# A change to a kernel

A Trainium2 kernel in Tile for eight cores. Each change is traced through the code before it is run; then its result is given, and at the end why.

## The inputs

From the reference program:

~~~python
D_MODEL = 1024
BATCH = 1
SEQ = 512
DEPTH = 1
HEAD_DIM = 64
H_FOX = 8
H_DSA = 8
W_FOX = H_FOX * HEAD_DIM
W_DSA = H_DSA * HEAD_DIM
MIX_WIDTH = W_FOX + W_DSA
H_IDX = 8
D_IDX = 64
TOPK_MAX = 256
Q_BLOCK = 128
EPS = 1e-6
IN_WIDTHS = (
    W_FOX, W_FOX, W_FOX,
    H_FOX,
    W_FOX,
    W_DSA, W_DSA, W_DSA,
    H_IDX * D_IDX,
    D_IDX,
    H_IDX,
    W_DSA,
)
N_IN = sum(IN_WIDTHS)
IN_SPLITS = tuple(int(v) for v in np.cumsum(IN_WIDTHS)[:-1])
kernel_name = "hybrid_fox_dsa_adaln_block"
_drawn_inputs = setup_float32
def setup_float32(seed: int = 0) -> dict:
    key = jax.random.key(0)
    ks = jax.random.split(key, 10)
    f32 = jnp.float32
    x = jax.random.normal(ks[0], (BATCH, SEQ, D_MODEL), f32)
    c = jax.random.normal(ks[1], (BATCH, D_MODEL), f32)
    w_mod = jax.random.normal(ks[2], (DEPTH, D_MODEL, 3 * D_MODEL), f32) * (0.5 * D_MODEL ** -0.5)
    b_mod = jax.random.normal(ks[3], (DEPTH, 3 * D_MODEL), f32) * 0.02
    norm_gain = 1.0 + 0.05 * jax.random.normal(ks[4], (DEPTH, D_MODEL), f32)
    w_in = jax.random.normal(ks[5], (DEPTH, D_MODEL, N_IN), f32) * (D_MODEL ** -0.5)
    b_forget = jax.random.normal(ks[6], (DEPTH, H_FOX), f32) * 0.1
    w_out = jax.random.normal(ks[7], (DEPTH, MIX_WIDTH, D_MODEL), f32) * (MIX_WIDTH ** -0.5)
    final_gain = 1.0 + 0.05 * jax.random.normal(ks[8], (D_MODEL,), f32)
    return {"x": x, "c": c, "w_mod": w_mod, "b_mod": b_mod, "norm_gain": norm_gain,
            "w_in": w_in, "b_forget": b_forget, "w_out": w_out, "final_gain": final_gain}
def setup_float32(seed=0):
    import zlib
    import numpy as np
    out = dict(_drawn_inputs(seed))
    spreads = {}
    factors = {'b_mod': 3.366, 'norm_gain': 2.771, 'b_forget': 8.0}
    for name, (base, spread) in spreads.items():
        noise = np.random.default_rng([zlib.crc32(name.encode()), seed]).standard_normal(out[name].shape)
        drawn = base * np.exp(spread * noise) if base else spread * noise
        out[name] = __import__('jax').numpy.asarray(drawn.astype(out[name].dtype))
    for name, factor in factors.items():
        out[name] = (out[name] * factor).astype(out[name].dtype)
    return out
def setup_inputs():
    return {k: jnp.asarray(v).astype(jnp.bfloat16) for k, v in setup_float32(0).items()}
~~~

## The kernel

This version passes the check below. Lines that stand in the diff are not repeated here, as marked.

~~~python
import numpy as np
import ml_dtypes
import concourse.bass as bass
from concourse import mybir
from concourse.masks import make_identity
bf = mybir.dt.bfloat16
f32 = mybir.dt.float32
AF = mybir.ActivationFunctionType
OP = mybir.AluOpType
AX = mybir.AxisListType
EIGHT = ("core_a", "core_b", "hbm")
GROUPS = [list(range(8))]
NEG = -1.0e30
FLOOR = -1.0e29
def input_shard_spec():
    return {
        "x": (None, EIGHT, None),
        "w_mod": (None, None, EIGHT),
        "w_out": (None, EIGHT, None),
    }
O_QA, O_KA, O_VA, O_F, O_GA = 0, 512, 1024, 1536, 1544
O_QB, O_KB, O_VB, O_QI, O_KI, O_WI, O_GB = 2056, 2568, 3080, 3592, 4104, 4168, 4176
def _tables():
    p = np.arange(128)
    ident = np.eye(128, dtype=np.float32)
    swap = np.zeros((128, 128), np.float32)
    swap[p, (p + 64) % 128] = 1.0
    pair = ident + swap
    sel = np.zeros((128, 2, 4, 8, 16), np.float32)
    for lane in p:
        r = lane % 64
        sel[lane, lane // 64, r // 16, :, r % 16] = 1.0
    causal = np.where(p[None, :] > p[:, None], NEG, 0.0).astype(np.float32)
    i2 = np.zeros((128, 64), np.float32)
    i2[p, p % 64] = 1.0
    bft = np.concatenate([ident, sel.reshape(128, 1024), causal, i2], axis=1).astype(ml_dtypes.bfloat16)
    tri = (p[:, None] <= p[None, :]).astype(np.float32)
    tm0 = np.concatenate([tri, np.ones((128, 384), np.float32)], axis=1)
    lanes = np.arange(128)
    r = lanes % 64
    col = np.arange(256)
    smat = (256 * (lanes // 64)[:, None] + col[None, :]).astype(np.float32)
    trow = np.stack([64 * (r // 8) + 8 * c + (r % 8) for c in range(8)], axis=1).astype(np.float32)
    e3 = np.zeros((128, 128), np.float32)
    e3[2, :] = 1.0
    expo = np.zeros((128, 64), np.float32)
    expo[:, 0:2], expo[:, 2] = 0.5, -0.5
    ft = np.concatenate([swap, pair, tm0, smat, i2, e3, pair], axis=1)
    slope = 2.0 ** (-(np.arange(8) + 1.0))
    al = np.zeros((2, 128 + 512), np.float32)
    al[:, :128] = np.repeat(slope, 16)[None, :]
    s = np.arange(512)
    al[0, 128:] = 256 * (s // 256)
    al[1, 128:] = s % 256
# ... lines 55 to 60 stand in the diff
    d_bft = nc.inline_tensor(bft_np, "t_bf")
    d_ft = nc.inline_tensor(ft_np, "t_f")
    d_tr = nc.inline_tensor(trow_np, "t_row")
    d_al = nc.inline_tensor(al_np, "t_al")
    out = outs[0][0]
    E = mybir.EngineType
    with tc.tile_pool(name="sb", bufs=1) as sb, tc.tile_pool(
        name="ps", bufs=1, space=bass.MemoryType.PSUM
    ) as ps, tc.manual_schedule():
        def mm_ps(dtype=f32, shape=(128, 512), tag="mm", bufs=2, name="mm"):
            return ps.tile(list(shape), dtype, tag=tag, bufs=bufs, name=name)
        def crit(name, dtype=f32):
            return mm_ps(dtype, tag="c", bufs=1, name=name)
        def big(name):
            return mm_ps(tag="big", bufs=4, name=name)
        def sbt(shape, dtype, name, **kw):
            return sb.tile(list(shape), dtype, name=name, **kw)
        wi = ins["w_in"][0].rearrange("(k p) n -> p k n", p=128)
        Wq = sbt([128, 8, 136], bf, "Wq")
        Wa = sbt([128, 8, 128], bf, "Wa")
# ... lines 81 to 100 stand in the diff
        nc.vector.memset(one2[:], 1.0)
        dum = sbt([1, 1], f32, "dum")
# ... lines 103 to 121 stand in the diff
            (recv,) = cc.sems
            inc = cc.remote_dma_broadcast_einops(dst, src, remote_sem=recv, **{kind: pat}, **kw)
            cc.wait_inc(recv, inc, acquire=[dst])
            cm.__exit__(None, None, None)
        gather = send
        sq = sbt([128, 512], bf, "sq")
        ssq = sbt([128, 1], f32, "ssq")
        nc.scalar.activation(sq[:], xo[:], AF.Square, accum_out=ssq[:])
        ptr = mm_ps(bf, name="ptr")
        for j in range(4):
            nc.tensor.transpose(ptr[:, 128 * j : 128 * j + 128], xo[:, 128 * j : 128 * j + 128], ident[:])
        xto = sbt([128, 8, 64], bf, "xto")
        nc.vector.tensor_copy(
            xto[:].rearrange("p (h j) t -> p j h t", h=2),
            ptr[:].rearrange("p (j h t) -> p j h t", j=4, h=2),
# ... lines 137 to 150 stand in the diff
        pss = mm_ps(name="pss")
# ... lines 152 to 161 stand in the diff
        Rf = RfA[:].rearrange("p r t -> p (r t)")
        pm = crit("pmod")
        for j in range(3):
            for k in range(8):
# ... lines 166 to 179 stand in the diff
        btab = sbt([128, 1216], bf, "btab")
        sel, causal, i2 = btab[:, 0:1024], btab[:, 1024:1152], btab[:, 1152:1216]
        wo = sbt([128, 1024], bf, "wo")
        fg = sbt([128, 512], bf, "fg")
        al = sbt([2, 640], bf, "al")
        bfg = sbt([128, 1], bf, "bfg")
        def hold(cell, src):
            nc.vector.tensor_copy(cell, src)
        hold(Wq[0:1, 0, 128:129], mod[0:1, 0:1])
        nc.sync.dma_start(out=Wq[:, :, 128:136], in_=wi[:, :, O_WI : O_WI + 8])
        load_w(Wa[:, :, 0:64], O_QA)
        load_w(Wa[:, :, 64:128], O_KA)
        nc.sync.dma_start(out=smat, in_=d_ft[:, 768:1024])
        nc.sync.dma_start(out=trow[:], in_=d_tr[:, bass.ds(pid, 1)])
# ... lines 194 to 205 stand in the diff
        WH = sbt([128, 8, 136], bf, "WH")
        WL = sbt([128, 8, 136], bf, "WL")
        bias = sbt([2, 136], f32, "bias")
        inv2 = sbt([2, 512], f32, "inv2")
        p1 = crit("p1")
        def bias_rows(dst, w, n):
            pb_ = mm_ps(name="pbias")
# ... lines 213 to 218 stand in the diff
                WL[:, k, 0:128], Wq[:, k, 0:128], am[:, k : k + 1], WH[:, k, 0:128], OP.mult, OP.subtract
            )
# ... lines 221 to 235 stand in the diff
            invo[:].rearrange("o (a j) -> o a j", j=8),
            inv2[:].rearrange("o (a s j) -> o s a j", s=8, j=8)[:, bass.ds(pidp, 1)].rearrange("o s a j -> o (s a) j"),
        )
        xTo = sbt([128, 8, 64], bf, "xTo")
        nc.gpsimd.tensor_copy(
            xTo[:].rearrange("p k (a j) -> p a k j", j=8),
            xT[:].rearrange("p a (k s j) -> p s a k j", s=8, j=8)[:, bass.ds(pidp, 1)].rearrange(
                "p o a k j -> p (o a) k j"
            ),
        )
        aw = sbt([128, 8, 8], f32, "aw")
# ... lines 247 to 253 stand in the diff
            return ap.rearrange("d (a s j) -> d a s j", s=8, a=8)
        qi = sbt([64, 512], f32, "qi")
# ... lines 256 to 284 stand in the diff
        bias_rows(bias[:, 128:136], Wq[:, :, 128:136], 8)
        pw = mm_ps(name="pw")
        for e in range(2):
            o = pw[64 * e : 64 * e + 64, 0:4]
            for k in range(8):
                nc.tensor.matmul(o, xTo[:, k, :], WH[:, k, 128 + e : 136 : 2], start=k == 0, stop=False)
                nc.tensor.matmul(o, xTo[:, k, :], WL[:, k, 128 + e : 136 : 2], start=False, stop=False)
# ... lines 292 to 325 stand in the diff
                nc.vector.tensor_scalar(rel[:, p_, :], tiles[p_][:], 0.0, None, OP.max)
            for f in range(2):
                nc.tensor.matmul(
# ... lines 329 to 339 stand in the diff
            for k in range(8):
                nc.tensor.matmul(t[:], ws[:, k, c0 : c0 + 128], xR[:, k, :], start=False, stop=k == 7)
            return t
        def s_t2():
            p2 = proj(was, wab, 0, "p2")
            qa = sbt([64, 512], bf, "qa")
            nc.scalar.mul(qa[:], p2[0:64, :], 0.125)
# ... lines 347 to 357 stand in the diff
            for t4 in range(4):
                pv = mm_ps(name="pv")
                for k in range(8):
                    nc.tensor.matmul(
                        pv[:, 0:129], xR[:, k, 128 * t4 : 128 * t4 + 128], S["wvs"][:, k, :], start=k == 0, stop=False
                    )
                nc.tensor.matmul(pv[:, 0:129], one2[:, 0:128], wvb[:], start=False, stop=True)
                nc.scalar.copy(fl[:, t4 : t4 + 1], pv[:, 128:129])
                nc.scalar.copy(va[:, t4, :], pv[:, 0:64])
                nc.scalar.copy(vb[:, t4, :], pv[:, 64:128])
            S.update(va=va, vb=vb, fl=fl)
        def s_f():
            bff = sbt([128, 1], f32, "bff")
            nc.gpsimd.tensor_copy(bff[:], bfg[:])
            z = sbt([128, 4], f32, "z")
            nc.gpsimd.tensor_scalar(z[:], S["fl"][:], bff[:], None, OP.add)
            nlf = sbt([128, 4], f32, "nlf")
            az = sbt([128, 4], f32, "az")
            nc.scalar.activation(az[:], z[:], AF.Abs)
            nc.scalar.activation(az[:], az[:], AF.Exp, scale=-1.0)
            nc.scalar.activation(az[:], az[:], AF.Ln, bias=1.0)
            rz = sbt([128, 4], f32, "rz")
            nc.scalar.activation(rz[:], z[:], AF.Relu, scale=-1.0)
            nc.gpsimd.tensor_tensor(nlf[:], az[:], rz[:], OP.add)
            S["nlf"] = nlf
        def s_cum():
            pcu = mm_ps(name="pcu")
            for i in range(4):
                n = 512 - 128 * i
                nc.tensor.matmul(
                    pcu[:, 128 * i : 512], S["nlf"][:, i : i + 1].broadcast_to([128, 128]), tm0[:, 0:n],
                    start=i == 0, stop=i == 3,
                )
            bcu = sbt([128, 512], f32, "bcu")
# ... lines 392 to 399 stand in the diff
                s_ = big("fs")
                nc.tensor.matmul(s_[:, 0:n], S["qa"][:, 128 * b : 128 * b + 128], S["ka"][:, 0:n], start=True, stop=False)
                nc.tensor.matmul(s_[:, n - 128 : n], ident[:], causal, start=False, stop=True)
                S["fs", b] = s_
        def s_fox1(b):
            n = 128 * (b + 1)
            lg = sbt([128, 512], f32, "lg", bufs=2)
            nm = sbt([128, 1], f32, "nm", bufs=2)
            nc.vector.tensor_tensor_reduce(lg[:, 0:n], S["fs", b][:, 0:n], S["bcu"][:, 0:n], 1.0, NEG, OP.add, OP.max, nm[:])
            nmn = sbt([128, 1], f32, "nmn", bufs=2)
            nc.scalar.mul(nmn[:], nm[:], -1.0)
            pb = sbt([128, 512], bf, "pb", bufs=2)
            rs = sbt([128, 1], f32, "rs", bufs=2)
            nc.scalar.activation(pb[:, 0:n], lg[:, 0:n], AF.Exp, bias=nmn[:], accum_out=rs[:])
            S["fx", b] = pb, rs
        def s_fox2(b):
            n = 128 * (b + 1)
            pb, rs = S["fx", b]
            rc = sbt([128, 1], f32, "rc", bufs=2)
            nc.vector.reciprocal(rc[:], rs[:])
            dg = sbt([128, 128], bf, "dg", bufs=2)
            nc.scalar.activation(dg[:], ident[:], AF.Copy, scale=rc[:])
            pt = mm_ps(name="pt")
            for j in range(b + 1):
                nc.tensor.matmul(
                    pt[:, 128 * j : 128 * j + 128], pb[:, 128 * j : 128 * j + 128], dg[:], start=True, stop=True
                )
            nc.scalar.copy(
                S["ptA"][:, 0 : b + 1, 128 * b : 128 * b + 128], pt[:, 0:n].rearrange("p (j q) -> p j q", q=128)
            )
        def s_pya():
            pya = mm_ps(name="pya")
            for j in range(4):
                nc.tensor.matmul(
                    pya[64:128, 128 * j : 512], S["va"][:, j, :], S["ptA"][:, j, 128 * j : 512], start=j == 0, stop=j == 3
                )
            ye = sbt([128, 512], f32, "ye")
            nc.scalar.copy(ye[64:128], pya[64:128, :])
            ya = sbt([128, 512], bf, "ya")
            nc.gpsimd.tensor_tensor(by_owner(ya[64:128]), nat(ye[64:128]), nat(S["sga"][64:128]), OP.mult)
            yao = sbt([128, 8, 64], bf, "yao")
            gather(yao[64:128], ya[64:128].rearrange("d (s r) -> d s r", s=8), "H d S r -> S d H r", "rearrange", "ya")
            S["yao"] = yao
        def s_yag():
            yag = sbt([128, 4, 64], bf, "yag")
# ... lines 445 to 478 stand in the diff
            nc.scalar.copy(sgg[64:128], S["sgbo"][64:128, 1::2, :])
            S["sgg"] = sgg
        qz = sbt([64, 16 + 1024], bf, "qz")
        def s_t3():
# ... lines 483 to 501 stand in the diff
                for j in range(4):
                    nc.tensor.matmul(
                        pg[:, 128 * j : 128 * j + 128], gb16[:, 4 * h + j : 4 * h + j + 1].broadcast_to([128, 128]), ident[:],
                        start=True, stop=True,
                    )
                gr = sbt([128, 512], bf, "gr", bufs=2)
                nc.scalar.copy(gr[:], pg[:])
                nc.gpsimd.tensor_tensor(woS[:, 512 * h : 512 * h + 512], gr[:], wo[:, 512 * h : 512 * h + 512], OP.mult)
            woA = sbt([128, 8, 1024], bf, "woA")
            gather(woA[:], woS[:], "R p f -> S p R f", "repeat", "wo")
            S["woA"] = woA
        dl = []
        def s_dl():
            for b in range(4):
                n = 128 * (b + 1)
                t = big("dl")
                nc.tensor.matmul(t[:, 0:n], al[:, 0:128], al[:, 128 : 128 + n], start=True, stop=False)
                for e in range(2):
                    for p_ in range(4):
                        h = 2 * p_ + e
                        c0 = 16 + (h * 4 + b) * 32 - 16 * e
                        nc.tensor.matmul(
                            t[32 * p_ : 32 * p_ + 32, 0:n], qz[:, c0 : c0 + 32], S["kbA"][:, h, 0:n],
# ... lines 525 to 546 stand in the diff
        cur = sc
        for i in range(16):
            nc.vector.max(vals[:, 8 * i : 8 * i + 8], cur[:])
            if i < 15:
                nc.vector.match_replace(wk[:], vals[:, 8 * i : 8 * i + 8], cur[:], 2 * NEG)
                cur = wk
# ... lines 553 to 558 stand in the diff
        thr = sbt([128, 1], f32, "thr")
        nc.vector.tensor_reduce(thr[:], mg[:], AX.X, OP.min)
# ... lines 561 to 567 stand in the diff
            s0, s1 = sel[:, 128 * b : 128 * b + 128], sel[:, 512 + 128 * b : 640 + 128 * b]
# ... lines 569 to 630 stand in the diff
~~~

## The check

Each version is built for the chip and then run in the instruction-level simulator with its race detector on. The run must end, and the outputs must be finite and agree with the reference within bounds. A version can fail by a data race, a semaphore race, a deadlock, NaN or inf, wrong values, a read of memory that it has not written, or a refusal by the build. The simulator fills memory that was never written with NaN and refuses most reads of bytes that still belong to an earlier tile. Tile gives a tile its slot at its first write; tiles of one tag take their slots in the order in which the code first writes them, while other ready work may be reordered; a deadlock over slots is found when the kernel is built.

## Change 1, to the kernel above

~~~diff
--- before.py
+++ after.py
@@ -55,6 +55,8 @@
     return bft, ft.astype(np.float32), trow, al.astype(ml_dtypes.bfloat16)
 WARM = 8
 WARM2 = 3
+WARM3 = 8
+XR1 = 5
 def kernel(tc, ins, outs):
     nc = tc.nc
     bft_np, ft_np, trow_np, al_np = _tables()
@@ -81,20 +83,21 @@
         Wv = sbt([128, 8, 129], bf, "Wv")
         Wb = sbt([128, 8, 256], bf, "Wb")
         xo = sbt([128, 512], bf, "xo")
+        stc = sbt([8, 128], bf, "stc")
+        st = sbt([32, 128], bf, "st")
+        wm = sbt([128, 8, 384], bf, "wm")
         nc.sync.dma_start(out=xo[0:64, :], in_=ins["x"][0][:, 0:512])
         nc.scalar.dma_start(out=xo[64:128, :], in_=ins["x"][0][:, 512:1024])
-        st = sbt([40, 128], bf, "st")
-        nc.sync.dma_start(out=st[0:8, :], in_=ins["c"][0].rearrange("(k p) -> k p", p=128))
-        wm = sbt([128, 8, 384], bf, "wm")
-        nc.scalar.dma_start(out=wm[:], in_=ins["w_mod"][0].rearrange("(k p) n -> p k n", p=128))
-        nc.sync.dma_start(out=st[8:16, :], in_=ins["norm_gain"][0].rearrange("(k p) -> k p", p=128))
-        nc.sync.dma_start(out=st[16:40, :], in_=ins["b_mod"][0].rearrange("(k p) -> k p", p=128))
+        nc.sync.dma_start(out=wm[:], in_=ins["w_mod"][0].rearrange("(k p) n -> p k n", p=128))
+        nc.scalar.dma_start(out=stc[:], in_=ins["c"][0].rearrange("(k p) -> k p", p=128))
         nc.scalar.dma_start(out=Wq[:, :, 64:128], in_=wi[:, :, O_KI : O_KI + 64])
         pid = nc.sync.partition_id()
         pidp = nc.gpsimd.partition_id()
         def load_w(dst, off, n=64):
             nc.sync.dma_start(out=dst, in_=wi[:, :, bass.ds(pid * n + off, n)])
         load_w(Wq[:, :, 0:64], O_QI)
+        nc.scalar.dma_start(out=st[0:8, :], in_=ins["norm_gain"][0].rearrange("(k p) -> k p", p=128))
+        nc.scalar.dma_start(out=st[8:32, :], in_=ins["b_mod"][0].rearrange("(k p) -> k p", p=128))
         zz = sbt([128, 512], bf, "zz")
         nc.vector.memset(zz[:], 0.0)
         one2 = sbt([2, 512], bf, "one2")
@@ -103,19 +106,24 @@
         nc.scalar.activation(dum[:], zz[0:1, 0:1], AF.Tanh)
         ident = sbt([128, 128], bf, "ident")
         make_identity(nc, ident[:])
-        expo = sbt([64, 1], f32, "expo")
-        nc.gpsimd.memset(expo[:], -0.5)
+        expo = sbt([64, 2], f32, "expo")
+        nc.gpsimd.memset(expo[:, 0:1], -0.5)
+        nc.gpsimd.memset(expo[:, 1:2], 0.5)
         half = sbt([128, 1], f32, "half")
         nc.gpsimd.memset(half[:], -0.5)
         i2f = sbt([128, 64], f32, "i2f")
         nc.vector.tensor_tensor(i2f[:], ident[:, 0:64], ident[:, 64:128], OP.add)
-        pair = sbt([128, 128], f32, "pair")
-        for u in range(2):
-            nc.vector.tensor_copy(pair[:, 64 * u : 64 * u + 64], i2f[:])
+        idf = ident[:].rearrange("k (c m) -> k m c", c=4)
+        i4 = sbt([128, 32], f32, "i4")
+        nc.vector.tensor_reduce(i4[:], idf, AX.X, OP.add)
+        pair = sbt([128, 2, 32], f32, "pair")
+        nc.vector.tensor_copy(pair[:], i4[:].unsqueeze(1).broadcast_to([128, 2, 32]))
+        perm = sbt([128, 2, 2, 32], bf, "perm")
+        nc.vector.tensor_copy(perm[:], ident[:].rearrange("k (h b r) -> k b h r", h=2, b=2))
         po = ps.tile([128, 512], f32, tag="o", bufs=1, name="po")
-        def warm(n):
+        def warm(n, t):
             for _ in range(n):
-                nc.tensor.matmul(po[:], zz[:, 0:128], zz[:], start=True, stop=True)
+                nc.tensor.matmul(t[:], zz[:, 0:128], zz[:], start=True, stop=True)
         def send(dst, src, pat, kind, stream, **kw):
             cm = tc.collective(replica_groups=GROUPS, shared_outs=[dst], sems=1, stream=stream)
             cc = cm.__enter__()
@@ -137,14 +145,14 @@
         )
         xT = sbt([128, 8, 512], bf, "xT")
         gather(xT[:], xto[:].rearrange("p k t -> p (k t)"), "R p f -> S p R f", "repeat", "x")
-        pst = mm_ps(bf, name="pst")
-        nc.tensor.transpose(pst[:, 0:40], st[:], ident[0:40, 0:40])
-        stT = sbt([128, 40], f32, "stT")
-        nc.vector.tensor_copy(stT[:], pst[:, 0:40])
+        psc_ = mm_ps(bf, name="psc_")
+        nc.tensor.transpose(psc_[:, 0:8], stc[:], ident[0:8, 0:8])
+        cT = sbt([128, 8], f32, "cT")
+        nc.vector.tensor_copy(cT[:], psc_[:, 0:8])
         th = sbt([128, 8], f32, "th")
-        nc.scalar.activation(th[:], stT[:, 0:8], AF.Tanh, scale=0.5)
+        nc.scalar.activation(th[:], cT[:], AF.Tanh, scale=0.5)
         caf = sbt([128, 8], f32, "caf")
-        nc.vector.scalar_tensor_tensor(caf[:], th[:], 1.0, stT[:, 0:8], OP.add, OP.mult)
+        nc.vector.scalar_tensor_tensor(caf[:], th[:], 1.0, cT[:], OP.add, OP.mult)
         ca = sbt([128, 8, 2], bf, "ca")
         nc.vector.tensor_copy(ca[:, :, 0], caf[:])
         nc.vector.tensor_tensor(ca[:, :, 1], caf[:], ca[:, :, 0], OP.subtract)
@@ -152,10 +160,13 @@
         nc.tensor.matmul(pss[0:64, 0:1], i2f[:], ssq[:], start=True, stop=True)
         ms = sbt([64, 1], f32, "ms")
         nc.vector.tensor_scalar(ms[:], pss[0:64, 0:1], 1.0 / 1024, 1e-6, OP.mult, OP.add)
-        rst = sbt([64, 1], f32, "rst")
-        nc.gpsimd.tensor_tensor(rst[:], ms[:], expo[:], OP.pow)
+        st2 = sbt([64, 2], f32, "st2")
+        nc.gpsimd.tensor_tensor(st2[:], ms[:].broadcast_to([64, 2]), expo[:], OP.pow)
+        mod = sbt([128, 4], f32, "mod")
+        nc.vector.memset(mod[:], 0.0)
+        nc.vector.tensor_copy(mod[0:64, 3:4], st2[:, 1:2])
         pso = mm_ps(name="pso")
-        nc.tensor.matmul(pso[:, 0:64], rst[:].broadcast_to([64, 128]), i2f[0:64, :], start=True, stop=True)
+        nc.tensor.matmul(pso[:, 0:64], st2[:, 0:1].broadcast_to([64, 128]), i2f[0:64, :], start=True, stop=True)
         sto = sbt([128, 64], f32, "sto")
         nc.vector.tensor_copy(sto[:], pso[:, 0:64])
         RfA = sbt([128, 8, 64], f32, "RfA")
@@ -166,14 +177,17 @@
                 nc.tensor.matmul(
                     pm[:, 2 * j : 2 * j + 2], wm[:, k, 128 * j : 128 * j + 128], ca[:, k, :], start=k == 0, stop=k == 7
                 )
-        mod = sbt([128, 3], f32, "mod")
-        nc.vector.tensor_reduce(mod[:], pm[:, 0:6].rearrange("p (j l) -> p j l", l=2), AX.X, OP.add)
-        modA = sbt([128, 8, 3], f32, "modA")
+        nc.vector.tensor_reduce(mod[:, 0:3], pm[:, 0:6].rearrange("p (j l) -> p j l", l=2), AX.X, OP.add)
+        modA = sbt([128, 8, 4], f32, "modA")
         gather(modA[:], mod[:], "R p f -> S p R f", "repeat", "m")
         gather(RfA[:], sto[:], "R p t -> S p R t", "repeat", "st")
-        modf = modA[:].rearrange("p r j -> p (r j)")
+        pst = mm_ps(bf, name="pst")
+        nc.tensor.transpose(pst[:, 0:32], st[:], ident[0:32, 0:32])
+        stT = sbt([128, 32], f32, "stT")
+        nc.vector.tensor_copy(stT[:], pst[:, 0:32])
+        mod3 = modA[:, :, 0:3]
         opb = sbt([128, 8], f32, "opb")
-        nc.vector.tensor_scalar(opb[:], stT[:, 24:32], 1.0, None, OP.add)
+        nc.vector.tensor_scalar(opb[:], stT[:, 16:24], 1.0, None, OP.add)
         ftab = sbt([128, 128 + 512 + 256], f32, "ftab")
         swap, tm0, smat = ftab[:, 0:128], ftab[:, 128:640], ftab[:, 640:896]
         trow = sbt([128, 1], f32, "trow")
@@ -194,12 +208,16 @@
         load_w(Wv[:, :, 0:64], O_VA)
         load_w(Wv[:, :, 64:128], O_VB)
         load_w(Wv[:, :, 128:129], O_F, n=1)
-        warm(WARM)
+        for i, o in enumerate([O_KB, O_GB, O_QB, O_GA]):
+            load_w(Wb[:, :, 64 * i : 64 * i + 64], o)
+        warm(WARM, po)
+        modc = sbt([128, 24], f32, "modc")
+        nc.vector.tensor_scalar(modc[:].rearrange("p (r j) -> p r j", j=3), mod3, 0.5, None, OP.mult)
         am = sbt([128, 8], f32, "am")
-        nc.vector.scalar_tensor_tensor(am[:], modf[:, 8:16], 0.5, opb[:], OP.mult, OP.add)
-        nc.vector.tensor_tensor(am[:], am[:], stT[:, 8:16], OP.mult)
+        nc.vector.tensor_tensor(am[:], modc[:, 8:16], opb[:], OP.add)
+        nc.vector.tensor_tensor(am[:], am[:], stT[:, 0:8], OP.mult)
         sh = sbt([128, 8], f32, "sh")
-        nc.vector.scalar_tensor_tensor(sh[:], modf[:, 0:8], 0.5, stT[:, 16:24], OP.mult, OP.add)
+        nc.vector.tensor_tensor(sh[:], modc[:, 0:8], stT[:, 8:16], OP.add)
         shl = sbt([128, 8, 2], bf, "shl")
         nc.vector.tensor_copy(shl[:, :, 0], sh[:])
         nc.vector.tensor_tensor(shl[:, :, 1], sh[:], shl[:, :, 0], OP.subtract)
@@ -213,6 +231,11 @@
             for k in range(8):
                 nc.tensor.matmul(pb_[0:2, 0:n], shl[:, k, :], w[:, k, :], start=k == 0, stop=k == 7)
             nc.scalar.copy(dst, pb_[0:2, 0:n])
+        pinv = mm_ps(name="pinv")
+        for r in range(8):
+            nc.tensor.matmul(
+                pinv[0:2, 64 * r : 64 * r + 64], modA[0:64, r, 3:4].broadcast_to([64, 2]), i2f[0:64, :], start=True, stop=True
+            )
         for k in range(8):
             nc.scalar.activation(WH[:, k, 0:128], Wq[:, k, 0:128], AF.Copy, scale=am[:, k : k + 1])
             nc.vector.scalar_tensor_tensor(
@@ -221,15 +244,28 @@
             xk = xT[:, :, 64 * k : 64 * k + 64]
             nc.tensor.matmul(p1[:], WH[:, k, 0:128], xk, start=k == 0, stop=False)
             nc.tensor.matmul(p1[:], WL[:, k, 0:128], xk, start=False, stop=False)
-            if k == 3:
-                nc.vector.reciprocal(inv2[:], Rf[0:2, :])
-            if k == 4:
-                bias_rows(bias[:, 0:128], Wq[:, :, 0:128], 128)
+            if k == 5:
+                pb_ = mm_ps(name="pbias")
+                for kk in range(8):
+                    nc.tensor.matmul(pb_[0:2, 0:128], shl[:, kk, :], Wq[:, kk, 0:128], start=kk == 0, stop=kk == 7)
+        nc.scalar.copy(bias[:, 0:128], pb_[0:2, 0:128])
+        nc.vector.tensor_copy(inv2[:], pinv[0:2, :])
         nc.tensor.matmul(p1[:], bias[:, 0:128], inv2[:], start=False, stop=True)
-        def scaled_w(w, n, name):
+        Rb = sbt([128, 512], bf, "Rb")
+        nc.scalar.copy(Rb[:], Rf)
+        xR = sbt([128, 8, 512], bf, "xR")
+        def make_xR(k):
+            nc.vector.tensor_tensor(
+                xR[:, k, :].rearrange("p (r t) -> p r t", r=8), xT[:, :, 64 * k : 64 * k + 64],
+                Rb[:].rearrange("p (r t) -> p r t", r=8), OP.mult,
+            )
+        def scaled_w(w, n, name, act):
             ws = sbt([128, 8, n], bf, name)
             for k in range(8):
-                nc.vector.tensor_scalar(ws[:, k, :], w[:, k, :], am[:, k : k + 1], None, OP.mult)
+                if act:
+                    nc.scalar.activation(ws[:, k, :], w[:, k, :], AF.Copy, scale=am[:, k : k + 1])
+                else:
+                    nc.vector.tensor_scalar(ws[:, k, :], w[:, k, :], am[:, k : k + 1], None, OP.mult)
             return ws
         invo = sbt([2, 64], f32, "invo")
         nc.gpsimd.tensor_copy(
@@ -247,7 +283,9 @@
         nc.vector.tensor_tensor(aw[:], Wq[:, :, 128:136], am[:].unsqueeze(2).broadcast_to([128, 8, 8]), OP.mult)
         nc.vector.tensor_copy(WH[:, :, 128:136], aw[:])
         nc.vector.tensor_tensor(WL[:, :, 128:136], aw[:], WH[:, :, 128:136], OP.subtract)
-        was = scaled_w(Wa, 128, "was")
+        for k in range(XR1):
+            make_xR(k)
+        was = scaled_w(Wa, 128, "was", True)
         def by_owner(ap):
             return ap.rearrange("d (s a j) -> d a s j", s=8, a=8)
         def nat(ap):
@@ -256,29 +294,21 @@
         nc.vector.tensor_copy(by_owner(qi[:])[:, 0:4], nat(p1[0:64, :])[:, 0:4])
         nc.scalar.copy(by_owner(qi[:])[:, 4:8], nat(p1[0:64, :])[:, 4:8])
         qio = sbt([128, 8, 64], f32, "qio")
-        for u in range(2):
-            gather(
-                qio[64 * u : 64 * u + 64], qi[:].rearrange("d (s r) -> d s r", s=8), "H d S r -> S d H r", "rearrange",
-                "qi%d" % u,
-            )
+        gather(qio[64:128], qi[:].rearrange("d (s r) -> d s r", s=8), "H d S r -> S d H r", "rearrange", "qi")
         ki = sbt([128, 512], f32, "ki")
         nc.vector.tensor_tensor(ki[64:128, :], p1[64:128, :], Rf[64:128, :], OP.mult)
         nc.scalar.copy(ki[0:64, :], ki[64:128, :])
-        Rb = sbt([128, 512], bf, "Rb")
-        nc.scalar.copy(Rb[:], Rf)
-        hold(Wb[0:1, 0, 0:1], qi[0:1, 0:1])
-        for i, o in enumerate([O_KB, O_GB, O_QB, O_GA]):
-            load_w(Wb[:, :, 64 * i : 64 * i + 64], o)
+        hold(wo[0:1, 0:1], qi[0:1, 0:1])
         nc.sync.dma_start(out=wo[:], in_=ins["w_out"][0])
         nc.sync.dma_start(out=tm0, in_=d_ft[:, 256:768])
         nc.sync.dma_start(out=bfg[:], in_=ins["b_forget"][:, bass.ds(pid, 1)].broadcast_to([128, 1]))
         nc.sync.dma_start(out=btab[:], in_=d_bft[:, 128:1344])
         nc.sync.dma_start(out=al[:], in_=d_al[:, :])
         nc.sync.dma_start(out=swap, in_=d_ft[:, 0:128])
-        for h in range(2):
+        for q in range(4):
             nc.sync.dma_start(
-                out=fg[64 * h : 64 * h + 64, :],
-                in_=ins["final_gain"][None, 512 * h : 512 * h + 512].broadcast_to([64, 512]),
+                out=fg[32 * q : 32 * q + 32, :],
+                in_=ins["final_gain"][None, 512 * (q % 2) : 512 * (q % 2) + 512].broadcast_to([32, 512]),
             )
         xr = sbt([128, 512], bf, "xr")
         gather(xr[:], xo[:], "R (h S j) f -> S (h R j) f", "rearrange", "xr", sizes=dict(h=2, j=8))
@@ -292,34 +322,37 @@
             nc.tensor.matmul(o, invo[:], bias[:, 128 + e : 136 : 2], start=False, stop=True)
         wab = sbt([2, 128], bf, "wab")
         bias_rows(wab[:], Wa, 128)
-        warm(WARM2)
+        wvb = sbt([2, 129], bf, "wvb")
+        bias_rows(wvb[:], Wv, 129)
+        wbb = sbt([2, 256], bf, "wbb")
+        bias_rows(wbb[:], Wb, 256)
+        warm(WARM2, po)
         wown = sbt([128, 4], f32, "wown")
         nc.vector.tensor_copy(wown[:], pw[:, 0:4])
         Wd = sbt([128, 4, 64], f32, "Wd")
         for p_ in range(4):
             nc.vector.tensor_scalar(Wd[:, p_, :], i2f[:], wown[:, p_ : p_ + 1], None, OP.mult)
-        xR = sbt([128, 8, 512], bf, "xR")
-        def make_xR(k):
-            nc.vector.tensor_tensor(
-                xR[:, k, :].rearrange("p (r t) -> p r t", r=8), xT[:, :, 64 * k : 64 * k + 64],
-                Rb[:].rearrange("p (r t) -> p r t", r=8), OP.mult,
-            )
         mk0 = sbt([128, 256], f32, "mk0")
         nc.vector.tensor_scalar(mk0[:], smat, trow[:], NEG, OP.is_gt, OP.mult)
         mk = sbt([128, 256], f32, "mk")
         nc.vector.scalar_tensor_tensor(mk[:], smat, -1e-20, mk0[:], OP.mult, OP.add)
-        for k in range(4):
+        for k in range(XR1, 8):
             make_xR(k)
+        S = {}
+        S["wvs"] = scaled_w(Wv, 129, "wvs", False)
+        S["wbs"] = scaled_w(Wb, 256, "wbs", True)
+        S["wbb"] = wbb
+        nc.vector.tensor_copy(qio[0:64, 0:4, :], qio[64:128, 0:4, :])
         rel = sbt([128, 4, 512], f32, "rel")
         psc = crit("psc")
         tiles = {}
-        for p_ in (0, 2, 1, 3):
+        for p_ in (2, 0, 3, 1):
             t = tiles[p_] = big("sc")
             u = slice(64 * (p_ // 2), 64 * (p_ // 2) + 64)
             nc.tensor.matmul(
                 t[:], qio[u, 2 * p_ : 2 * p_ + 2, :].rearrange("d h r -> d (h r)"), ki[u, :], start=True, stop=True
             )
-        for i, p_ in enumerate((0, 2, 1, 3)):
+        for i, p_ in enumerate((2, 0, 3, 1)):
             if p_ < 2:
                 nc.scalar.activation(rel[:, p_, :], tiles[p_][:], AF.Relu)
             else:
@@ -329,11 +362,8 @@
                     psc[64 * f : 64 * f + 64, 0:256], Wd[:, p_, :], rel[:, p_, 256 * f : 256 * f + 256],
                     start=i == 0, stop=i == 3,
                 )
-        for k in range(4, 8):
-            make_xR(k)
         sc = sbt([128, 256], f32, "sc")
         nc.vector.tensor_tensor(sc[:], psc[:, 0:256], mk[:], OP.add)
-        S = {}
         def proj(ws, b_, c0, name):
             t = mm_ps(name=name)
             nc.tensor.matmul(t[:], b_[:, c0 : c0 + 128], one2[:], start=True, stop=False)
@@ -347,11 +377,7 @@
             ka = sbt([64, 512], bf, "ka")
             nc.scalar.copy(ka[:], p2[64:128, :])
             S.update(qa=qa, ka=ka)
-        def s_wv():
-            S["wvs"] = scaled_w(Wv, 129, "wvs")
         def s_v():
-            wvb = sbt([2, 129], bf, "wvb")
-            bias_rows(wvb[:], Wv, 129)
             va = sbt([128, 4, 64], bf, "va")
             vb = sbt([128, 4, 64], bf, "vb")
             fl = sbt([128, 4], f32, "fl")
@@ -392,8 +418,6 @@
             nc.scalar.copy(bcu[:], pcu[:])
             S["bcu"] = bcu
             S["ptA"] = sbt([128, 4, 512], bf, "ptA")
-        def s_wb():
-            S["wbs"] = scaled_w(Wb, 256, "wbs")
         def s_foxl():
             for b in range(4):
                 n = 128 * (b + 1)
@@ -445,34 +469,35 @@
             nc.scalar.copy(yag[0:64], S["yao"][64:128, 0::2, :])
             nc.scalar.copy(yag[64:128], S["yao"][64:128, 1::2, :])
             S["yag"] = yag
-        def silu(p, dst, permute):
+        def silu1(p, name):
+            t1 = sbt([128, 512], f32, "sl_t" + name)
+            t2 = sbt([128, 512], f32, "sl_g" + name)
+            nc.scalar.mul(t2[64:128], p[64:128], 0.5)
+            return t1, t2
+        def silu2(t, dst, permute):
+            t1, t2 = t
             u = slice(64, 128)
-            t1 = sbt([128, 512], f32, "sl_t", bufs=2)
-            t2 = sbt([128, 512], f32, "sl_g", bufs=2)
-            nc.scalar.activation(t1[u], p[u], AF.Tanh, scale=0.5)
-            nc.scalar.copy(t2[u], p[u])
-            nc.scalar.activation(t1[u], t1[u], AF.Copy, scale=0.5, bias=0.5)
+            nc.scalar.activation(t1[u], t2[u], AF.Tanh)
             a, b, c = dst[u], t1[u], t2[u]
             if permute:
                 a, b, c = by_owner(a), nat(b), nat(c)
-            nc.gpsimd.tensor_tensor(a, b, c, OP.mult)
-        def s_wbb():
-            wbb = sbt([2, 256], bf, "wbb")
-            bias_rows(wbb[:], Wb, 256)
-            S["wbb"] = wbb
+            nc.gpsimd.scalar_tensor_tensor(a, b, 1.0, c, OP.add, OP.mult)
         def s_t4():
             p4 = proj(S["wbs"], S["wbb"], 0, "p4")
             kb = sbt([64, 512], bf, "kb")
             nc.scalar.copy(kb[:], p4[0:64, :])
+            S["t4"] = silu1(p4, "b")
             kbA = sbt([64, 8, 512], bf, "kbA")
             gather(kbA[:], kb[:], "R p f -> S p R f", "repeat", "kb")
             vbA = sbt([128, 8, 256], bf, "vbA")
             gather(vbA[:], S["vb"][:].rearrange("p a d -> p (a d)"), "R p f -> S p R f", "repeat", "vb")
+            S.update(kbA=kbA, vbA=vbA)
+        def s_t4b():
             sgb = sbt([128, 512], bf, "sgb")
-            silu(p4, sgb, True)
+            silu2(S["t4"], sgb, True)
             sgbo = sbt([128, 8, 64], bf, "sgbo")
             gather(sgbo[64:128], sgb[64:128].rearrange("d (s r) -> d s r", s=8), "H d S r -> S d H r", "rearrange", "gb")
-            S.update(kbA=kbA, vbA=vbA, sgbo=sgbo)
+            S.update(sgbo=sgbo)
         def s_sgg():
             sgg = sbt([128, 4, 64], bf, "sgg")
             nc.scalar.copy(sgg[0:64], S["sgbo"][64:128, 0::2, :])
@@ -483,19 +508,21 @@
             p3 = proj(S["wbs"], S["wbb"], 128, "p3")
             qb = sbt([64, 512], bf, "qb")
             nc.scalar.mul(by_owner(qb[:]), nat(p3[0:64, :]), 0.125)
-            qbo = sbt([64, 8, 64], bf, "qbo")
+            qbo = S["qbo"] = sbt([64, 8, 64], bf, "qbo")
             gather(qbo[:], qb[:].rearrange("d (s r) -> d s r", s=8), "H d S r -> S d H r", "rearrange", "qb")
+            S["t3"] = silu1(p3, "a")
+        def s_t3b():
             sga = sbt([128, 512], bf, "sga")
-            silu(p3, sga, False)
+            silu2(S["t3"], sga, False)
             nc.gpsimd.memset(qz[:], 0.0)
             nc.gpsimd.tensor_copy(
                 qz[:, 16:1040].rearrange("d (hb i) -> d hb i", i=32)[:, :, 0:16],
-                qbo[:].rearrange("d h (b i) -> d (h b) i", i=16),
+                S["qbo"][:].rearrange("d h (b i) -> d (h b) i", i=16),
             )
             S["sga"] = sga
         def s_wo():
             gb16 = sbt([128, 8], bf, "gb16")
-            nc.vector.scalar_tensor_tensor(gb16[:], modf[:, 16:24], 0.5, stT[:, 32:40], OP.mult, OP.add)
+            nc.vector.tensor_tensor(gb16[:], modc[:, 16:24], stT[:, 24:32], OP.add)
             woS = sbt([128, 1024], bf, "woS")
             for h in range(2):
                 pg = mm_ps(name="pg")
@@ -525,22 +552,26 @@
                             start=False, stop=False, tile_position=(0, 32 * p_),
                         )
                 dl.append(t)
-        def s_po():
-            nc.tensor.matmul(po[:], ident[:], xr[:], start=True, stop=False)
+        def out_proj(bh, y, w0, last):
             for p_ in range(4):
                 for h in range(2):
+                    q = 64 * bh + 32 * h
                     nc.tensor.matmul(
-                        po[64 * h : 64 * h + 64, :], S["yag"][:, p_, :], S["woA"][:, p_, 512 * h : 512 * h + 512],
-                        start=False, stop=False,
+                        po[q : q + 32, :], y(p_), S["woA"][:, w0 + p_, 512 * h : 512 * h + 512],
+                        start=False, stop=last and p_ == 3, tile_position=(0, q),
                     )
+        def s_po():
+            nc.tensor.matmul(po[:], perm[:].rearrange("k b h r -> k (b h r)"), xr[:], start=True, stop=False)
+            for bh in range(2):
+                out_proj(bh, lambda p_: S["yag"][:, p_, 32 * bh : 32 * bh + 32], 0, False)
         def fox1(b):
             return lambda: s_fox1(b)
         def fox2(b):
             return lambda: s_fox2(b)
         stages = {
-            0: [s_t2, s_wv], 1: [s_v], 2: [s_f, s_wb, s_wo], 3: [s_wbb, s_t4], 4: [s_cum, s_foxl],
-            6: [s_t3], 7: [fox1(0)], 8: [fox1(1), fox2(0)], 9: [fox1(2), fox2(1)], 10: [fox1(3), fox2(2)], 11: [fox2(3), s_sgg],
-            12: [s_pya, s_dl], 13: [s_yag], 14: [s_po],
+            0: [s_t2, s_v, s_f, s_wo], 1: [s_t4], 3: [s_cum, s_foxl, s_t3],
+            6: [fox1(0)], 7: [fox1(1), fox2(0)], 8: [fox1(2), fox2(1)], 9: [fox1(3), fox2(2)], 10: [fox2(3), s_t4b, s_t3b],
+            12: [s_pya, s_sgg, s_dl], 13: [s_yag], 14: [s_po],
         }
         vals = sbt([128, 128], f32, "vals")
         wk = sbt([128, 256], f32, "wk")
@@ -553,6 +584,7 @@
             for f in stages.get(i, ()):
                 f()
         psw = crit("psw")
+        warm(WARM3, psw)
         nc.tensor.matmul(psw[:, 0:128], swap, vals[:, ::-1], start=True, stop=True)
         mg = sbt([128, 128], f32, "mg")
         nc.vector.scalar_tensor_tensor(mg[:], vals[:], FLOOR, psw[:, 0:128], OP.max, OP.max)
@@ -561,7 +593,7 @@
         mb = sbt([128, 256], bf, "mb")
         nc.vector.tensor_scalar(mb[:], sc[:], thr[:], NEG, OP.is_lt, OP.mult)
         vbA, woA, sgg = S["vbA"], S["woA"], S["sgg"]
-        ptB = sb.tile([128, 4, 8, 4, 16], bf, name="ptB")
+        st_ = {}
         for b in range(4):
             n = 128 * (b + 1)
             t = dl[b]
@@ -569,62 +601,80 @@
             m = min(n, 256)
             nc.tensor.matmul(t[:, 0:m], s0, mb[:, 0:m], start=False, stop=n <= 256)
             if n > 256:
-                nc.tensor.matmul(
-                    t[:, 256:n], s1, mb[:, 0 : n - 256], start=False, stop=True
-                )
-            nm = sb.tile([128, 1], f32, name="nmB", bufs=4)
+                nc.tensor.matmul(t[:, 256:n], s1, mb[:, 0 : n - 256], start=False, stop=True)
+        for b in range(4):
+            n = 128 * (b + 1)
+            t = dl[b]
+            nm = sbt([128, 1], f32, "nmB", bufs=4)
             nc.vector.tensor_reduce(nm[:], t[:, 0:n], AX.X, OP.max, negate=True)
-            pb = sb.tile([128, 512], bf, name="pbB", bufs=4)
-            rs = sb.tile([128, 1], f32, name="rsB", bufs=4)
+            pb = sbt([128, 512], bf, "pbB", bufs=4)
+            rs = sbt([128, 1], f32, "rsB", bufs=4)
             nc.scalar.activation(pb[:, 0:n], t[:, 0:n], AF.Exp, bias=nm[:], accum_out=rs[:])
-            rc = sb.tile([128, 1], f32, name="rcB", bufs=4)
+            st_[b] = pb, rs
+        ptB = sbt([128, 4, 8, 4, 16], bf, "ptB")
+        def dsa_t(b):
+            n = 128 * (b + 1)
+            pb, rs = st_[b]
+            rc = sbt([128, 1], f32, "rcB", bufs=4)
             nc.vector.reciprocal(rc[:], rs[:])
-            dg = sb.tile([128, 128], bf, name="dgB", bufs=4)
+            dg = sbt([128, 128], bf, "dgB", bufs=4)
             nc.vector.tensor_scalar(dg[:], ident[:], rc[:], None, OP.mult)
-            pt = mm_ps(name="ptb")
+            pt = crit("ptb") if b == 2 else mm_ps(name="ptb")
             for j in range(b + 1):
                 nc.tensor.matmul(
                     pt[:, 128 * j : 128 * j + 128], pb[:, 128 * j : 128 * j + 128], dg[:], start=True, stop=True
                 )
             dst = ptB[:, 0 : b + 1, :, b, :]
             src = pt[:, 0:n].rearrange("p (j h i) -> p j h i", h=8, i=16)
-            if b % 2 == 0:
+            if b in (0, 3):
                 nc.vector.tensor_copy(dst, src)
             else:
                 nc.scalar.copy(dst, src)
-        py = mm_ps(name="py")
-        for p_ in range(4):
-            for e in range(2):
-                h = 2 * p_ + e
-                for j in range(4):
-                    nc.tensor.matmul(
-                        py[64 * e : 64 * e + 64, 64 * p_ + 16 * j : 64 * p_ + 64],
-                        vbA[:, h, 64 * j : 64 * j + 64], ptB[:, j, h, j:4, :].rearrange("p b i -> p (b i)"),
-                        start=j == 0, stop=j == 3,
-                    )
-        yb = sb.tile([128, 4, 64], bf, name="yb")
-        nc.vector.tensor_tensor(yb[:].rearrange("p a r -> p (a r)"), py[:, 0:256], sgg[:].rearrange("p a r -> p (a r)"), OP.mult)
-        for p_ in range(4):
-            for h in range(2):
-                nc.tensor.matmul(
-                    po[64 * h : 64 * h + 64, :], yb[:, p_, :], woA[:, 4 + p_, 512 * h : 512 * h + 512],
-                    start=False, stop=p_ == 3,
-                )
-        sq2 = sb.tile([128, 512], bf, name="sq2")
-        ssq2 = sb.tile([128, 1], f32, name="ssq2")
-        nc.scalar.activation(sq2[:], po[:], AF.Square, accum_out=ssq2[:])
-        pss2 = mm_ps(name="pss2")
-        nc.tensor.matmul(pss2[:, 0:1], pair[:], ssq2[:], start=True, stop=True)
-        ms2 = sb.tile([128, 1], f32, name="ms2")
-        nc.vector.tensor_scalar(ms2[:], pss2[:, 0:1], 1.0 / 1024, 1e-6, OP.mult, OP.add)
-        rstd2 = sb.tile([128, 1], f32, name="rstd2")
-        nc.gpsimd.tensor_tensor(rstd2[:], ms2[:], half[:], OP.pow)
-        on = sb.tile([128, 512], bf, name="on")
-        nc.vector.scalar_tensor_tensor(on[:], po[:], rstd2[:], fg[:], OP.mult, OP.mult)
-        oA = sb.tile([128, 8, 512], bf, name="oA")
-        gather(oA[:], on[:], "R p f -> S p R f", "repeat", "o")
-        ov = out.rearrange("(a s j) (h f) -> h s a j f", s=8, j=8, h=2)
-        for s in range(8):
-            for h in range(2):
-                eng = nc.sync if h == 0 else nc.scalar
-                eng.dma_start(out=ov[h, s], in_=oA[64 * h : 64 * h + 64, s, :])
+        onA = sbt([128, 512], bf, "on")
+        oN = sbt([128, 4, 2, 512], bf, "oN")
+        def finish(bh):
+            q = slice(64 * bh, 64 * bh + 64)
+            py = mm_ps(name="py")
+            for p_ in range(4):
+                for e in range(2):
+                    h = 2 * p_ + e
+                    nj = 2 * bh + 2
+                    for j in range(nj):
+                        b0 = max(j, 2 * bh)
+                        nc.tensor.matmul(
+                            py[64 * e : 64 * e + 64, 32 * p_ + 16 * (b0 - 2 * bh) : 32 * p_ + 32],
+                            vbA[:, h, 64 * j : 64 * j + 64],
+                            ptB[:, j, h, b0 : 2 * bh + 2, :].rearrange("p b i -> p (b i)"),
+                            start=j == 0, stop=j == nj - 1,
+                        )
+            yb = sbt([128, 4, 32], bf, "yb", bufs=2)
+            nc.vector.tensor_tensor(
+                yb[:], py[:, 0:128].rearrange("p (a r) -> p a r", a=4), sgg[:, :, 32 * bh : 32 * bh + 32], OP.mult
+            )
+            out_proj(bh, lambda p_: yb[:, p_, :], 4, True)
+            sq2 = sbt([128, 512], bf, "sq2")
+            ssq2 = sbt([128, 1], f32, "ssq2", bufs=2)
+            nc.scalar.activation(sq2[q], po[q], AF.Square, accum_out=ssq2[q])
+            pss2 = mm_ps(name="pss2")
+            nc.tensor.matmul(
+                pss2[q, 0:1], pair[q].rearrange("k a r -> k (a r)"), ssq2[q], start=True, stop=True
+            )
+            ms2 = sbt([128, 1], f32, "ms2", bufs=2)
+            nc.vector.tensor_scalar(ms2[q], pss2[q, 0:1], 1.0 / 1024, 1e-6, OP.mult, OP.add)
+            rstd2 = sbt([128, 1], f32, "rstd2", bufs=2)
+            nc.gpsimd.tensor_tensor(rstd2[q], ms2[q], half[q], OP.pow)
+            nc.vector.scalar_tensor_tensor(onA[q], po[q], rstd2[q], fg[q], OP.mult, OP.mult)
+            gather(
+                oN[:, 2 * bh : 2 * bh + 2], onA[q], "R (h b e j) f -> S (e R j) b h f", "repeat", "o%d" % bh,
+                sizes=dict(h=2, b=2, e=2, j=8),
+            )
+            nc.sync.dma_start(
+                out=out.rearrange("(b p) d -> p b d", p=128)[:, 2 * bh : 2 * bh + 2, :],
+                in_=oN[:, 2 * bh : 2 * bh + 2].rearrange("p b h f -> p b (h f)"),
+            )
+        dsa_t(0)
+        dsa_t(1)
+        dsa_t(2)
+        dsa_t(3)
+        finish(0)
+        finish(1)
~~~

### Trace

1. Hunks in order.
- `WARM3`, `XR1` are added. `stc` [8,128] is split from `st`, now [32,128]; the `wm` load moves to sync.
- `expo` becomes [64,2] and `pair` [128,2,32]; `i4` and `perm` [128,2,2,32] are new; `warm` takes a target.
- `psc_`/`cT` replace the c columns of `stT`. `st2` holds powers -0.5 and 0.5; `mod` gets column 3; `modA` is [128,8,4]; `pst` moves later.
- `Wb` loads move up; `modc` replaces `modf`. `pinv` (tag mm) feeds `inv2`. `pbias` moves to k==5.
- `Rb`, `xR`, scaled weights and bias rows move earlier; `scaled_w` gains an ACT branch.
- `qio` uses one gather plus a copy; `fg` goes in four 32-row pieces; score order is (2,0,3,1).
- `silu` is split into `silu1`/`silu2`; the stages are reordered.
- `po` is laid out as (b h r) with 32-row tiles; `psw` is warmed; the DSA tail is split into `dsa_t` and `finish(bh)`, with `oN` and two output gathers.

2. Parameter columns. `st[0:8]` is the gain and `st[8:32]` is b_mod, so `stT` 0:8 is gain, 8:16 shift, 16:24 scale, 24:32 gate. `opb` reads 16:24, `am` multiplies by 0:8, `sh` adds 8:16 and `gb16` adds 24:32. `modc` packs `modA[:, :, 0:3]` as 3r+j, the flat order that `modf` had, and the 0.5 is applied once. Every index agrees.

3. Is `mod` column 3 defined on all rows before it is gathered? `nc.vector.memset(mod[:], 0.0)` covers [128,4]; `mod[0:64, 3:4]` takes `st2[:, 1:2]`; the reduce writes 0:3. Nothing stays NaN. `st2` is a GpSimd instruction with only SBUF operands.

4. Does `pinv` equal the inverse of `Rf`? For rows 0..63, `i2f` is the identity. The matmul for r=0 writes columns 0:64 with the square root of ms for rank 0's tokens; r=3 writes 192:256; r=7 writes 448:512. That is RfA's (r t) order. Each matmul has start=True and clears bits in bank × quadrant, but the Trainium skill's PSUM page says that data stay, and nothing accumulates here. All of 0:512 is written before `tensor_copy(inv2[:], pinv[0:2, :])`.

5. Can the two mm slots deadlock? `pst` is released by the copy to `stT`. `pinv` then takes one slot and `pbias` at k==5 the other. No further mm tile is written before `nc.scalar.copy(bias...)` and the `inv2` copy, which need no later tile. Later `pw` holds a slot while three `pbias` tiles follow through the other, each copied out within `bias_rows`; `wown` then frees `pw`. This closes.

6. Tag c: `pmod`, `p1`, `psc`, `psw`, then `ptb` for b==2. `sc` reads `psc` before `psw`; `mg` reads `psw` before `ptb`. The zero matmuls of `warm(WARM3, psw)` are followed by a start=True matmul on the columns read. The banks are 2+1+4+1=8. Tag big: the four `sc` tiles are read into `rel`, the four `fs` tiles by fox1 in stages 6..9, and `s_dl` comes at 12. This closes.

7. Stage names. `s_v` and `s_t4` find `wvs`, `wbs` and `wbb` before the loop; `S["vb"]` is set in stage 0 and read in stage 1. `S["t4"]` and `S["t3"]` exist before stage 10. `sga`, `qz` and `sgbo` exist at 12, where `s_pya`, `s_sgg` and `s_dl` read them. `xR` is complete after `range(XR1, 8)`. Each name precedes its read.

8. `qio`: p_=2 and 3 read rows 64:128, heads 4..7; p_=0 and 1 read rows 0:64, heads 0..3. The copy writes `qio[0:64, 0:4, :]`, exactly heads 0..3. The first matmul, p_=2, uses gathered rows. `psc` starts on i==0, the p_=2 trip, and stops on i==3. No unwritten row is read.

9. Silu. `t2`=0.5p, `t1`=tanh(t2), and the result is (t1+1)·t2 = p·sigmoid(p). Only rows 64:128 are written and read. Is `nc.gpsimd.scalar_tensor_tensor` accepted with three free dims per operand? All operands are SBUF, so the PSUM ban does not bite. The Trainium skill does not say whether GpSimd takes this form. It stays a residual build risk.

10. `po` layout. `perm` gives lhsT[k,(b h r)] = ident[k,(h b r)], so row 64b+32h+r receives `xr` row 64h+32b+r. `out_proj` writes q=64bh+32h with columns 32bh..32bh+31 of `yag`, each column being 8a+j. Thus bh=0 holds a=0..3, tokens below 256. `fg` piece q uses half q%2, which is h. The first matmul has start=True on all 128 rows and the later ones start=False, so each adds once. `tile_position=(0, q)` matches the output row, at 0, 32, 64 and 96.

11. `pair`: `i4[k,m]` is 1 where k%32==m. For rows 64:128, output (a,r) sums rows 64+r and 96+r, the two feature halves. K=64 and M=64 start at the same row, 0 or 64. Norm sums are correct.

12. `finish` loops. bh=0: j=0 has b0=0 and writes 32 columns; j=1 has b0=1, columns 16:32, stop. bh=1: j=0,1,2 have b0=2, and j=3 has b0=3. Group p_=0 ends before p_=1 starts on those quadrants. `ptB` reads need b≥j, and `dsa_t(b)` writes j=0..b; all four calls precede `finish(0)`. `yb` multiplies one PSUM operand by one SBUF operand.

13. Does `finish(1)` on PE collide with reads of `po[0:64]`? The accesses lie in one bank but different quadrants, which the PSUM page says run clean together; in addition the tile framework orders same-bank accesses of two engines within a tensor. Within each half, ACT's Square and the DVE read are both tracked against `out_proj`. `onA` halves are disjoint rows. No collision remains.

14. Output gather. Rows of `onA[q]` are (h b e j), 2·2·2·8=64. With a=4bh+2b+e and source rank R, the token is 64a+8R+j = 128(2bh+b)+64e+8R+j. The destination partition (e R j) and free (b h f) fit `oN[:, 2bh:2bh+2]`, and the store writes blocks 2bh and 2bh+1 with columns (h f). The receive wait acquires `dst`, and the store is traced after it. `finish(1)`'s remote bytes lie in the other half of each partition, so they do not touch the first store's source. Can one DMA pattern carry this partition split? The DMA page forbids stepping partitions in a later dim. The helper's lowering is left out; `xr` already uses "R (h S j) f -> S (h R j) f", a split with a gap in rows, but combining `repeat` with `sizes` is new. This stays open as a smaller risk.

15. Space. `oN` is 4·2·512·2=8192 bytes per partition, as `oA` was. The four silu tiles total 8192 bytes as before. Other additions are small.

16. Removed waits. `hold(Wb...)` only delayed the loads; the `Wb` consumers still depend on the DMAs. `hold(wo...)` writes one cell before the `wo` load, a tracked overwrite. The old `reciprocal` on `Rf` is gone, and `Rb` still follows RfA's gather.

17. Weighing. No certain fault was found. The riskiest new access is the second remote write into `oN` beside the first store, closed by `oN[:, 2 * bh : 2 * bh + 2]` being disjoint for bh=0 and 1. What remains is acceptance by the build of the GpSimd instruction and of the split `repeat` pattern. The forecast is a pass, with a build refusal as the main alternative.

Verdict before the run: it passes the check (chance of passing: 77 in 100).

### Result

The version was refused by the build.

~~~text
AssertionError: scalar_tensor_tensor: out lowers to [[512, 64], [8, 8], [64, 8], [1, 8]], which has 3 free dimensions of more than one element; the compiler back end takes at most two besides the partition dimension (contiguous dimensions merge: slice or rearrange the operand so that they do, or issue one scalar_tensor_tensor per outer index) (the compiler back end: "ScalarTensorTensor instruction requires 2D or 3D inputs")
~~~

## Trying a fix

Step 9 names this risk. In `silu2` with `permute`, `by_owner(a)` gives the message's free dimensions a=[8, 8], s=[64, 8] and j=[1, 8], one above the limit of two. The added `scalar_tensor_tensor` set it off; the earlier `tensor_tensor` took the same output.

~~~diff
--- before.py
+++ after.py
@@ -479,8 +479,9 @@
             u = slice(64, 128)
             nc.scalar.activation(t1[u], t2[u], AF.Tanh)
+            nc.gpsimd.tensor_scalar(t1[u], t1[u], 1.0, None, OP.add)
             a, b, c = dst[u], t1[u], t2[u]
             if permute:
                 a, b, c = by_owner(a), nat(b), nat(c)
-            nc.gpsimd.scalar_tensor_tensor(a, b, 1.0, c, OP.add, OP.mult)
+            nc.gpsimd.tensor_tensor(a, b, c, OP.mult)
         def s_t4():
             p4 = proj(S["wbs"], S["wbb"], 0, "p4")
~~~

The add of 1 runs in place on contiguous rows 64:128, and the product uses the `tensor_tensor` form that passed before with this permuted output. The value stays (tanh + 1) times half of p, with no new tile or slot. The first refusal may have hidden another one, above all the split `repeat` gather into `oN`, or a race in the new tail. A pass is more likely than not. Chance of passing: 72 in 100.

The patched version was refused by the build.

~~~text
concourse._compat.FailWithoutRetryException: the broadcast trigger word walks at most two data dims; after merging this transfer needs 4: ["h", "b", "e", "j"] (contiguous run: "f")
~~~

### A second try, on top of the first

The first fault is gone, and another one that it hid now shows: the build gets past `silu2` and refuses a broadcast. The dims "h", "b", "e", "j" with the run "f" are those of the gather into `oN` in `finish`. Its source rows are (h b e j), while the destination puts R between e and j on the partitions and b and h on the free axis. So no two of the four merge, and the trigger walks at most two. Change 1 added that pattern; `xr` needs only h and j. A repair must send each half through a pattern that walks few dims. The earlier "R p f -> S p R f" does, on 64 rows. The token order then moves to the stores: source row 32h+8a+j of half bh from rank s is token 64(4bh+a)+8s+j.

~~~diff
--- before.py
+++ after.py
@@ -633,5 +633,6 @@
                 nc.scalar.copy(dst, src)
         onA = sbt([128, 512], bf, "on")
-        oN = sbt([128, 4, 2, 512], bf, "oN")
+        oA = sbt([128, 8, 512], bf, "oA")
+        ov = out.rearrange("(a s j) (h f) -> h s a j f", s=8, j=8, h=2)
         def finish(bh):
             q = slice(64 * bh, 64 * bh + 64)
@@ -666,12 +667,10 @@
             nc.gpsimd.tensor_tensor(rstd2[q], ms2[q], half[q], OP.pow)
             nc.vector.scalar_tensor_tensor(onA[q], po[q], rstd2[q], fg[q], OP.mult, OP.mult)
-            gather(
-                oN[:, 2 * bh : 2 * bh + 2], onA[q], "R (h b e j) f -> S (e R j) b h f", "repeat", "o%d" % bh,
-                sizes=dict(h=2, b=2, e=2, j=8),
-            )
-            nc.sync.dma_start(
-                out=out.rearrange("(b p) d -> p b d", p=128)[:, 2 * bh : 2 * bh + 2, :],
-                in_=oN[:, 2 * bh : 2 * bh + 2].rearrange("p b h f -> p b (h f)"),
-            )
+            gather(oA[q], onA[q], "R p f -> S p R f", "repeat", "o%d" % bh)
+            for s in range(8):
+                for h in range(2):
+                    r0 = 64 * bh + 32 * h
+                    eng = nc.sync if h == 0 else nc.scalar
+                    eng.dma_start(out=ov[h, s, 4 * bh : 4 * bh + 4], in_=oA[r0 : r0 + 32, s, :])
         dsa_t(0)
         dsa_t(1)
~~~

The gather keeps one partition dim and the contiguous run, so it stays within two. The two halves remain separate, on disjoint rows of `oA`, and each store reads 32 rows of its own half. `oA` takes 8192 bytes per partition, the same as `oN`. The stores become 32 small DMAs in the form that passed before. What remains is a race or wrong values elsewhere in the reordered stages or in the 32-row tiles, which no run has reached yet. Chance of passing: 74 in 100.

The patched version passed the check.

The pass bears out both causes: the two-instruction gate and the gather over rows "R p f -> S p R f" build, and the values agree. Neither hunk was run apart in a passing version, and nothing was run on a chip. The patch cures both faults. It gives up the fused add and multiply, the `oN` layout and one store per half: 32 stores of 32 rows replace two. The halves stay separate.

## Why change 1 failed

Two rules of the build decide the case, and both come from its messages. The first: `scalar_tensor_tensor` takes at most two free dimensions that do not merge. Before the change the permuted product was a `tensor_tensor`, to which this limit was not applied. The `False` call for `sga` passes flat slices and was not the one refused.

The second: a broadcast's trigger walks at most two data dims besides its contiguous run, counted after merging. Two dims merge only if they are neighbours in the same order in both source and destination. In the gather into `oN`, b and e adjoin in the source, but e is on the partitions and b on the free axis in the destination. The dims h and b adjoin in both, but in opposite order, and R parts e from j. Before the change the final gather had one row dim p on both sides and left the token order to the stores, and `xr` walked two dims.

On a chip. The build refuses this version, so no program exists and nothing reaches a chip.

The trace in hindsight. Step 9 reached the first place and left it as "a residual build risk", with a forecast of a pass on top. It did not write out the strides. Its words "per operand" hold only before merging: `nat` steps 64, 8 and 1 with count 8 each, which merges into one dimension, so only the `by_owner` output keeps three. It did not ask whether acceptance by `tensor_tensor` carries over to another opcode. The other `scalar_tensor_tensor` calls printed in the changed version, for `caf`, `WL`, `mk`, `mg` and the output scaling, have operands with one free dimension, so none vouches for the new form. The limit itself had to be known.

Step 14 was near the second fault. It proved the token arithmetic and doubted the partition split and the combining of `repeat` with `sizes`, but it called this "a smaller risk" and did not count dims that fail to merge. Its precedent `xr` walks two, the new pattern four. That count would have set the two apart, though the limit of two also had to be known. The first refusal hid this one.

To carry over. For any new or changed `scalar_tensor_tensor`, such as one fused from a permuted `tensor_tensor`, write out each operand's [step, count] list, merge what is contiguous, and check that at most two free dimensions remain; the old opcode's acceptance of the view proves nothing for the new one. For a new broadcast pattern, merge the dims that adjoin in the same order in both source and destination, then count: at most two may remain besides the contiguous run.
